# A change to a kernel

A Trainium2 kernel in raw Bass. Each change is traced through the code before it is run; then its result is given, and at the end why.

## The inputs

From the reference program:

~~~python
D_MODEL = 2048
BATCH = 1
SEQ = 256
DEPTH = 1
ATTN_WIDTH = D_MODEL // 2
SSM_WIDTH = D_MODEL - ATTN_WIDTH
HEAD_DIM = 128
N_HEADS = ATTN_WIDTH // HEAD_DIM
ROT_DIM = HEAD_DIM // 4
ROPE_THETA = 500000.0
DILATED_PATTERNS = ((128, 1), (512, 4), (2048, 16))
ATT_BLOCK = 128
SSM_GROUP = 16
N_SSM_GROUPS = SSM_WIDTH // SSM_GROUP
SSM_STATE = 64
DT_MIN = 1e-3
DT_MAX = 1e-1
D_FF = -(-8 * D_MODEL // (3 * 256)) * 256
IN_WIDTH = 3 * ATTN_WIDTH + SSM_WIDTH
RMS_EPS = 1e-6
N_MEM = 256
LRU_WIDTH = D_MODEL
LRU_BLOCKS = 16
LRU_BLOCK_DIM = LRU_WIDTH // LRU_BLOCKS
CONV_WIDTH = 4
LRU_C = 8.0
N_Q_HEADS = 16
N_KV_HEADS = 4
Q_GROUP = N_Q_HEADS // N_KV_HEADS
WINDOW = 128
BLOCK = 128
N_X_HEADS = 4
X_HEAD_DIM = D_MODEL // N_X_HEADS
D_FF_2 = 4 * D_MODEL
N_BRANCH = 3
ROPE_THETA_2 = 10000.0
EPS = 1e-6
SPLITS = (LRU_WIDTH, LRU_WIDTH, N_Q_HEADS * HEAD_DIM, N_KV_HEADS * HEAD_DIM,
          N_KV_HEADS * HEAD_DIM, N_X_HEADS * X_HEAD_DIM, N_BRANCH * D_MODEL)
def setup_inputs(seed=0):
    out = dict(first_inputs(seed))
    for name, value in second_inputs(seed + 1).items():
        if name != "x":
            out[name + "_2"] = value
    return out
def setup_inputs(seed=0):
    import zlib
    import numpy as np
    out = dict(_drawn_inputs(seed))
    spreads = {}
    factors = {'norm1_g': 5.095,
     'a_re': 200.0,
     'log_dt': 2.679,
     'b_re': 12.067,
     'b_im': 12.04,
     'c_re': 11.556,
     'c_im': 12.088,
     'b_glu': 8.0,
     'norm2_g': 2.972,
     'norm_mem_2': 6.925,
     'br_f_2': 200.0,
     'bi_f_2': 190.862,
     'br_b_2': 200.0,
     'bi_b_2': 193.295,
     'attn_sink_2': 176.576,
     'conv_b_2': 8.0,
     'wr_f_2': 4.773,
     'wi_f_2': 2.736,
     'wr_b_2': 4.746,
     'wi_b_2': 2.699,
     'a_im': 3.06,
     'w_br_attn_2': 3.225}
    for name, (base, spread) in spreads.items():
        noise = np.random.default_rng([zlib.crc32(name.encode()), seed]).standard_normal(out[name].shape)
        drawn = base * np.exp(spread * noise) if base else spread * noise
        out[name] = __import__('jax').numpy.asarray(drawn.astype(out[name].dtype))
    for name, factor in factors.items():
        out[name] = (out[name] * factor).astype(out[name].dtype)
    return out
~~~

## The kernel

This version passes the check below. Parts that the changes do not touch are left out, as marked.

~~~python
import math
from contextlib import ExitStack
import numpy as np
import concourse.bass as bass
from concourse import mybir
D = 2048
T = 256
P = 128
KT = D // P
AW = 1024
HD = 128
H1 = AW // HD
# ... lines 13 to 35 left out
class At:
    def __init__(self, reg, k, c):
        self.reg, self.k, self.c = reg, k, c
    def __call__(self, mul=1, add=0):
        c = mul * self.c + add
        if self.reg is None:
# ... lines 42 to 52 left out
def wait(eng, sem, value):
    if not isinstance(value, int) or value > 0:
        eng.wait_ge(sem, value)
def ix(value, n=1):
    return slice(value, value + n) if isinstance(value, int) else bass.ds(value, n)
class Gemm:
    bodies_before = evacs_before = 0
    def __init__(self, w, bodies, unroll=1, blocks=1):
        self.w, self.bodies, self.unroll, self.blocks = w, bodies, unroll, blocks
        self.kt = w.shape[3] // GC
        self.first, self.evacs = Gemm.bodies_before, Gemm.evacs_before
# ... lines 64 to 78 left out
def program(nc, A, out):
# ... lines 80 to 94 left out
    lru_in, lru_gate = Gemm(A["w_lru_in"], 4), Gemm(A["w_lru_gate"], 4)
    in_q2 = Gemm(A["w_in_q2"], 4)
    in_k2, in_v2 = Gemm(A["w_in_k2"], 1), Gemm(A["w_in_v2"], 1)
    in_qm = Gemm(A["w_in_qm"], 4)
# ... lines 99 to 102 left out
    stages += [lru_in, lru_gate, in_q2, in_k2, in_v2, in_qm] + branches + [out2] + [g for pair in ffn2 for g in pair]
    ctx = ExitStack()
    with ctx:
# ... lines 106 to 118 left out
        Q2 = sb("late", [P, 4096])
        WK = sb("work", [P, 4096])
# ... lines 121 to 126 left out
        rms = sb("rms", [P, 2, T])
# ... lines 128 to 137 left out
        def vec(name, a=0, n=None):
            start, size = VEC[name]
            n = size - a if n is None else n
            return vecs[:, start + a:start + a + n] if isinstance(a, int) else vecs[:, bass.ds(a + start, n)]
        def view(buf, at, shape):
            n = int(np.prod(shape))
            v = buf[:, at:at + n]
            return v if len(shape) == 1 else v.rearrange("p (a b) -> p a b", b=shape[1])
        q2, wk = Q2, WK
        fcyc, kcyc, acyc = view(q2, 0, [T]), view(q2, 256, [T]), view(q2, 512, [T])
        sin_t = [view(q2, 768 + 512 * n, [T]) for n in range(2)]
        cos_t = [view(q2, 1024 + 512 * n, [T]) for n in range(2)]
        prod_c, prod_s = view(q2, 1792, [2, T]), view(q2, 2304, [2, T])
        state_g = view(q2, 2816, [2, T])
        state_h = [view(q2, 3328, [2, T]), masks[:, 1, :].rearrange("p (a t) -> p a t", a=2)]
        state_h += [gate_rows[:, n, :].rearrange("p (a t) -> p a t", a=2) for n in range(2)]
        c_stage = view(wk, 2816, [2, P])
        qk_rot, rot_tmp = view(wk, 0, [2, T]), view(wk, 512, [2, T])
        probs, probs_t = view(wk, 1024, [2, T]), view(wk, 1536, [2, T])
        v_stage = view(wk, 2048, [2, P])
        mem_raw = [view(wk, 0, [4, T]), view(wk, 1024, [4, T]), ZP[:, 24:28, :], ZP[:, 28:32, :]]
        b_raw = [view(q2, 0, [PAIRS, 32]), view(q2, 1024, [PAIRS, 32])]
        b_bar = [view(q2, 2048, [PAIRS, 32]), view(q2, 3072, [PAIRS, 32])]
        h_rows = H[:, :, :].rearrange("p a t -> p (a t)").rearrange("p (n d) -> p n d", n=2)
        hg_rows = Q2[:, :].rearrange("p (n d) -> p n d", n=2)
        final_row = ZP[:, KT:KT + UT, :].rearrange("p a t -> p (a t)")
        y_rows = ZP[:, 0:KT, :].rearrange("p a t -> p (a t)").rearrange("p (n d) -> p n d", n=2)
        yg_rows = ZP[:, KT:2 * KT, :].rearrange("p a t -> p (a t)").rearrange("p (n d) -> p n d", n=2)
        post_rows = [view(wk, 0, [D]), view(wk, D, [D])]
# ... lines 167 to 172 stand in the diff
        merged = ZP[:, KT:2 * KT, :].rearrange("p a t -> p (a t)").rearrange("p (n d) -> p n d", n=2)
        q_late = Q2[:, :].rearrange("p (a t) -> p a t", t=T)
        lru_xc = [view(wk, 1792 * n, [T]) for n in range(2)]
        lru_a = [view(wk, 1792 * n + 256, [2, T]) for n in range(2)]
        lru_w = [view(wk, 1792 * n + 768, [2, T]) for n in range(2)]
        lru_i = [view(wk, 1792 * n + 1280, [2, T]) for n in range(2)]
        lru_tmp = [view(wk, 3584, [2, T]), acc[:, :, :]]
        lru_weights = [masks[:, n, :].rearrange("p (m n) -> p m n", m=4) for n in range(2)]
        pos_raw, ang, ang_tmp = wk[:, 0:T], wk[:, 256:512], wk[:, 512:768]
        k2, v2 = view(wk, 0, [4, T]), view(wk, 1024, [2, 4 * P])
        q_rot, scores2 = view(wk, 2048, [T]), view(wk, 2304, [2, T])
        probs2_t, v2_stage = view(wk, 2816, [2, T]), view(wk, 3328, [2, P])
        probs2 = view(wk, 3584, [2, T])
        qm_stage, mk, mv = view(wk, 0, [4, T]), view(wk, 1024, [4, T]), view(wk, 2048, [4, GC])
        m_probs, m_probs_t = view(wk, 3072, [2, T]), view(wk, 3584, [2, T])
        values = ZP[:, 3 * UT:4 * UT, :].rearrange("p a t -> p (a t)").rearrange("p (k c) -> p k c", k=2)
        by_head = ZP[:, :, :].rearrange("p (a b) t -> p b a t", b=H1)
        def heads(h, first, n):
            v = by_head[:, ix(h()), first:first + n, :]
            return v.rearrange("p b a t -> p (b a) t") if n > 1 else v.rearrange("p b a t -> p (b a t)")
        def v_head(h):
            return values[:, :, ix(h(HD), HD)]
# ... lines 195 to 205 left out
        evac = [sem(f"evac{n}") for n in range(2)]
# ... lines 207 to 215 left out
        hi_done, lo_done, mm_done = sem("hi_done"), sem("lo_done"), sem("mm_done")
# ... lines 217 to 229 left out
        k_cos, k_roped, mkv_in, qm_staged = sem("k_cos"), sem("k_roped"), sem("mkv_in"), sem("qm_staged")
# ... lines 231 to 233 left out
        u_done, scans_done, dirs_summed, lru_y = sem("u_done"), sem("scans_done"), sem("dirs_summed"), sem("lru_y")
# ... lines 235 to 243 left out
        half_done, scaled, silu_scaled = sem("half_done"), sem("scaled"), sem("silu_scaled")
# ... lines 245 to 252 left out
        def parts_loaded(eng, q, i):
            wait(eng, bu_done, q(4, i - 1))
            step = in_scratch[ix(q()), 32 * i:32 * i + 32]
# ... lines 256 to 260 left out
        def _(sp):
            sp.dma_start(vecs[:, :], A["vecs"]).then_inc(vecs_in, 16)
            first_tile = {in_qk: 0, in_v: 2, mem_k: 3, mem_v: 5}
            def next_parts(g, b, j):
                q, half = b.halved().plus(first_tile[g]), b.c % 2
                if j == 2 and g is in_qk and b() == 0:
# ... lines 267 to 269 left out
                elif j == 1 and not (g is in_qk and b() == 0):
                    parts_loaded(sp, q, 2 * half + 1)
                if j == 5:
                    parts_loaded(sp, q.plus(half), 2 - 2 * half)
            for g in stages:
                if g is mem_k:
                    sp.wait_ge(late_out, 32)
                for b, _ in g.stretches(sp, peel=g in (in_u, in_qk, out_attn)):
                    for j in range(SLOTS):
                        if g is in_u and b() == 0 and j < 4:
                            sp.dma_start(H[:, 4 * j:4 * j + 4, :], A["x"][:, 4 * j:4 * j + 4, :]).then_inc(x_in[j], 16)
                        wait(sp, lo_done, b(SLOTS, SLOTS * g.first + j - RING + 1))
                        sp.dma_start(RAW[:, j % RING:j % RING + 1, 0:g.kt * GC],
                                     g.w[ix(b(2, j // UNITS)), j % UNITS].rearrange("a p n -> p a n"))\
# ... lines 284 to 286 left out
                        if g is out_attn and j % 4 == 2 and 2 * b() + j // 4 < 3:
                            parts_loaded(sp, At(None, 0, 7), 2 * b() + j // 4 + 1)
                        if g in branches and j == 4 and b.c % 2 == 0:
                            wait(sp, evac[1], b(1, g.evacs - 1))
                            sp.dma_start(bias_row[:, :], A["gate_bias_rows"][ix(b.halved()(1, 4 * branches.index(g)))]
# ... lines 292 to 298 left out
        def _(pe):
            def first_of(b):
                return isinstance(b(), int) and b() == 0
            def rows(g, b, j, operands, squared=False, rows_before=False):
# ... lines 303 to 305 left out
                if i == 0 and first_of(block.plus(-(block.c % 2))) and not rows_before:
                    pe.wait_ge(evac[block()], g.evacs)
                elif i == 0:
                    wait(pe, evac[0], block(1, g.evacs - 1))
                    wait(pe, evac[1], block(1, g.evacs - 1))
# ... lines 311 to 326 left out
            def units(g, b, j, operands, tokens_out=False, rows_before=False):
                wait(pe, lo_done, b(SLOTS, SLOTS * g.first + j + 1))
                per = UNITS // g.blocks
                group, i = b.times(g.blocks).plus(j // (2 * per)), j % per
                p = j // per % 2
                if i == 0 and rows_before and j < UNITS:
                    pe.wait_ge(evac[0], g.evacs - 1 + p)
                    pe.wait_ge(evac[1], g.evacs - 1 + p)
                elif i == 0:
                    wait(pe, evac[p], group(1, g.evacs))
                xh, xl, off = operands
                for n in range(2):
                    for k in range(g.kt):
                        kk = off + i * g.kt + k
                        first, end = i == 0 and k == 0, i == per - 1 and k == g.kt - 1
                        o = GP[:, 2 * p + n, 0:T]
                        if tokens_out:
                            cols = slice(k * GC, (k + 1) * GC)
                            wh, wl = HI[:, j % RING, cols], LO[:, j % RING, cols]
                            ah, al = xh[:, kk, n * P:(n + 1) * P], xl[:, kk, n * P:(n + 1) * P]
                            pe.matmul(o, ah, wh, start=first, stop=False)
                            pe.matmul(o, al, wh, start=False, stop=False)
                            mm = pe.matmul(o, ah, wl, start=False, stop=end)
                        else:
                            cols = slice(k * GC + n * P, k * GC + (n + 1) * P)
                            wh, wl = HI[:, j % RING, cols], LO[:, j % RING, cols]
                            pe.matmul(o, wh, xh[:, kk, :], start=first, stop=False)
                            pe.matmul(o, wh, xl[:, kk, :], start=False, stop=False)
                            mm = pe.matmul(o, wl, xh[:, kk, :], start=False, stop=end)
                mm.then_inc(mm_done, 1)
            def unit_pairs(g, b, j, rows_before):
                p = j // UNITS
                wait(pe, lo_done, b(SLOTS, SLOTS * g.first + j + 1))
                if j % UNITS == 0 and rows_before:
                    pe.wait_ge(evac[0], g.evacs - 1 + p)
                    pe.wait_ge(evac[1], g.evacs - 1 + p)
                elif j % UNITS == 0:
                    wait(pe, evac[p], b(1, g.evacs))
                for k in range(g.kt):
                    kk = (j % UNITS) * g.kt + k
                    first, end = j % UNITS == 0 and k == 0, j % UNITS == UNITS - 1 and k == g.kt - 1
                    for n in range(2):
                        cols = slice(k * GC + n * P, k * GC + (n + 1) * P)
                        pe.matmul(GP[:, 2 * p + n, :], HI[:, j % RING, cols], XS[:, kk, :, :].rearrange("p a t -> p (a t)"),
                                  start=first, stop=False)
                    for n in range(2):
                        cols = slice(k * GC + n * P, k * GC + (n + 1) * P)
                        mm = pe.matmul(GP[:, 2 * p + n, 0:T], LO[:, j % RING, cols], XS[:, kk, 0, :], start=False, stop=end)
                mm.then_inc(mm_done, 1)
# ... lines 376 to 391 left out
            def ssm(slot, b, q0):
                q, half = b.halved().plus(q0), b.c % 2
# ... lines 394 to 425 left out
            def rows_spread(n):
                pe.wait_ge(row_diag, n + 1)
                pe.matmul(bank_a[:, 0, :], ones[:, :], rms[:, 1, :], start=True, stop=True).then_inc(row_spread, 1)
# ... lines 429 to 436 left out
            def residual_turned(c, before, source):
                if before:
                    pe.wait_ge(hg_done, c + 1)
                else:
                    pe.wait_ge(evac[0], out_ssm.evacs + c + 1)
                    pe.wait_ge(evac[1], out_ssm.evacs + c + 1)
# ... lines 443 to 454 left out
            for b, _ in in_u.stretches(pe, peel=True):
                for j in range(SLOTS):
# ... lines 457 to 463 left out
                    units(in_u, b, j, x)
            for b, _ in in_qk.stretches(pe, peel=True):
                for j in range(SLOTS):
                    ssm(j, b, 0)
                    units(in_qk, b, j, x)
# ... lines 469 to 473 left out
            for b, _ in mem_k.stretches(pe, peel=True):
                for j in range(SLOTS):
# ... lines 476 to 479 left out
                    units(mem_k, b, j, u, rows_before=first_of(b))
# ... lines 481 to 486 left out
            for b, _ in out_attn.stretches(pe, peel=True):
                for j in range(SLOTS):
# ... lines 489 to 497 left out
                    rows(out_attn, b, j, x, rows_before=True)
            ssm_out(q7)
            for b, _ in glu.stretches(pe, peel=True):
                for j in range(SLOTS):
                    if j < 2:
                        pe.wait_ge(yl_done, (1, 3)[j])
                    units(glu, b, j, (XH, XL, UT), rows_before=True)
# ... lines 505 to 512 left out
            for n, (up, down) in enumerate(ffn1):
                for b, _ in up.stretches(pe, peel=True):
                    for j in range(SLOTS):
                        if n == 0 and first_of(b):
# ... lines 517 to 522 left out
                        unit_pairs(up, b, j, rows_before=first_of(b))
# ... lines 524 to 543 left out
            for b, _ in lru_in.stretches(pe, peel=True):
                for j in range(SLOTS):
                    if first_of(b):
                        if j == 1:
                            residual_turned(3, 4, hg_rows)
                        if j < 4:
# ... lines 550 to 556 stand in the diff
                    lru(j, b, 0)
                    units(lru_gate, b, j, x)
            for b, _ in in_q2.stretches(pe, peel=False):
                for j in range(SLOTS):
                    lru(j, b, 4)
                    units(in_q2, b, j, x)
# ... lines 563 to 572 stand in the diff
                    if slot == 4 * n + 2:
                        wait(pe, rope_done, h(1, H1 + 1))
                        wait(pe, masked, h(1, H1))
                        kv = k2[:, ix(b.halved()()), :].rearrange("p a t -> p (a t)")
                        for t in range(2):
# ... lines 578 to 599 left out
            def memory(slot, b):
                h, half = b.halved(), b.c % 2
                if slot == 6 and half == 0:
# ... lines 603 to 609 left out
                if slot == 3 and half == 1:
# ... lines 611 to 616 left out
                if slot == 5 and half == 1:
# ... lines 618 to 634 left out
            for n, g in enumerate(branches):
                for b, _ in g.stretches(pe, peel=True):
                    for j in range(SLOTS):
# ... lines 638 to 649 left out
                        rows(g, b, j, u if b.c % 2 else x, rows_before=n > 0)
            for b, _ in out2.stretches(pe, peel=True):
                for j in range(SLOTS):
# ... lines 653 to 656 left out
                    rows(out2, b, j, x, squared=True, rows_before=True)
# ... lines 658 to 667 left out
            for n, (up, down) in enumerate(ffn2):
                for b, _ in up.stretches(pe, peel=True):
                    for j in range(SLOTS):
                        if n == 0 and first_of(b):
                            if j == 0:
                                pe.wait_ge(y_sq, 8)
                                pe.wait_ge(evac[1], up.evacs)
# ... lines 675 to 680 left out
                            if j == 7:
                                pe.wait_ge(z_diag, 1)
                                pe.wait_ge(pre_lo, 4)
                                pe.matmul(bank_a[:, 0, :], ones[:, :], rms[:, 1, :], start=True, stop=True).then_inc(z_row, 1)
                        unit_pairs(up, b, j, rows_before=first_of(b))
# ... lines 686 to 699 left out
        def stream(eng, g, split, late, events, tail=None):
            for b, _ in g.stretches(eng, peel=True):
                for j in range(SLOTS):
                    split(g, b, j)
                    if j >= LAG:
                        events(j - LAG, b)
                    elif isinstance(b(), int) and b() == 0:
                        if late:
                            late[0](SLOTS - LAG + j, late[1])
                        if j == LAG - 1 and tail:
                            tail()
                    else:
                        events(SLOTS - LAG + j, b.before())
            return events, At(None, 0, g.bodies - 1)
        @block.scalar
        def _(act):
# ... lines 716 to 720 left out
            def upper(g, b, j):
# ... lines 722 to 733 left out
            def nothing(slot, b):
# ... lines 735 to 769 left out
            def in_u_events(slot, b):
# ... lines 771 to 776 left out
                if slot == 0 and b() == 1:
                    act.wait_ge(evac[1], in_u.evacs + 1)
# ... lines 779 to 827 left out
            def upper_out(h):
                wait(act, pv_done, h(1, 1))
                act.activation(XH[:, ix(h()), :], bank_a[:, 0:1, :], ACT.Copy).then_inc(oh_done, 1)
            def qk_events(slot, b):
                ssm(slot, b, 0)
                if b() == 0 and slot == 0:
                    act.wait_ge(evac[1], in_u.evacs + 2)
# ... lines 835 to 849 left out
            def mem_out(scratch, g, p, b):
                wait(act, evac[p], b(1, g.evacs + 1))
                act.dma_start(scratch[ix(b(2, p))].rearrange("a p k t -> p (a k) t"), mem_stage[p]).then_inc(memkv_out[p], 16)
# ... lines 853 to 890 left out
            def glu_events(slot, b):
                gidx, half = slot // 2, slot // 4
# ... lines 893 to 898 left out
                if slot in (3, 7):
                    act.wait_ge(gated, half + 1)
                    act.activation(UH[:, 4 * half:4 * half + 4, :], ZP[:, UT + 4 * half:UT + 4 * half + 4, :], ACT.Copy)\
                       .then_inc(gh_done, 1)
            late = stream(act, glu, upper, late, glu_events, tail=gelu_y)
# ... lines 904 to 913 left out
            def out_ssm_events(slot, b):
                if slot == 7:
                    for n in range(2):
                        act.wait_ge(evac[n], out_ssm.evacs + b() + 1)
# ... lines 918 to 922 left out
            late = stream(act, out_ssm, upper, late, blocks(out_ssm_events))
            act.wait_ge(ol_done, H1)
            act.dma_start(pos_raw.bitcast(i32), A["positions"]).then_inc(pos_in, 16)
            def half_out(g, b, slot, dst):
                wait(act, mm_done, b(SLOTS, SLOTS * g.first + slot + 1))
                p = slot // 4
                act.activation(dst, GP[:, 2 * p:2 * p + 2, T:2 * T], ACT.Copy).then_inc(half_done, 1)
            def gated_upper(b, first):
                wait(act, act_gated, b(1, first + 1))
                act.activation(UH[:, ix(b(2), 2), :], ZP[:, 6:8, :], ACT.Copy).then_inc(act_hi, 1)
            def up_events(g, first):
                def f(slot, b):
# ... lines 935 to 939 left out
                    if slot in (3, 7):
                        half_out(g, b, slot, ZP[:, 8:10, :])
# ... lines 942 to 951 left out
            def last_down_events(slot, b):
                if slot == 7:
                    for n in range(2):
                        act.wait_ge(evac[n], ffn1[2][1].evacs + b() + 1)
# ... lines 956 to 970 left out
            done = 0
            for n, (up, down) in enumerate(ffn1):
                late = stream(act, up, upper, late, up_events(up, done), tail=last_residual_hi if n == 0 else None)
                late = stream(act, down, upper, late, down_after(up, done, last_down_events if n == 2 else nothing),
                              tail=(second_constants, lru_constants, None)[n])
                done += up.bodies
# ... lines 977 to 988 left out
            def gelu_gate(b):
                wait(act, evac[0], b(1, lru_gate.evacs))
                wait(act, evac[1], b(1, lru_gate.evacs))
                t = gr[:, ix(b(4, -4), 4), :]
                act.activation(t, t, ACT.Gelu_apprx_tanh).then_inc(gr_done, 1)
            def lru(slot, b, before):
                c = b.plus(before)
                if slot == 3:
                    for n in range(2):
                        wait(act, lru_mm, c(2, n + 1))
                        wait(act, scans_done, c(2, n - 1))
# ... lines 1000 to 1004 left out
                if slot == 4:
                    wait(act, lru_y, c(2))
                    for n in range(2):
                        wait(act, sig_gates, c(2, n + 1))
                        for d in range(2):
                            ins = act.activation(lru_w[n][:, d, :], lru_a[n][:, d, :], ACT.Tanh, scale=small[:, 15, ix(c(2, 16 * d + n))])
                    ins.then_inc(gap_done, 1)
                    wait(act, gap_done, c(1, 1))
                    for n in range(2):
                        for d in range(2):
                            ins = act.activation(lru_a[n][:, d, :], lru_a[n][:, d, :], ACT.Exp, scale=small[:, 16, ix(c(2, 16 * d + n))])
# ... lines 1016 to 1025 left out
                if slot == 1 and isinstance(b(), int) and b() == 0:
                    gelu_gate(At(None, 0, 4))
                lru(slot, b, 4)
            def qm_events(slot, b):
                if slot == 5:
# ... lines 1031 to 1043 stand in the diff
                for n in range(2):
                    h = b.times(2).plus(-n)
                    if isinstance(h(), int) and not 0 <= h() < 16:
                        continue
                    if slot == 4 - 4 * n:
# ... lines 1049 to 1057 left out
                    if slot == 7 - 4 * n:
                        wait(act, pv_done, h(1, H1 + 1))
                        act.activation(q_late[:, ix(h()), :], bank_b[:, 0:1, :], ACT.Copy).then_inc(oh_done, 1)
            def v2_head(b, n):
                kv = b.halved() if n == 0 or b.c % 2 else b.plus(-2).halved()
                return v2[:, :, ix(kv(HD), HD)]
            def gates(n, slot, b):
                if slot == 5 and body_before(b, n):
                    (b, n) = body_before(b, n)
                    if b.c % 2 == 0:
                        for t in range(2):
                            wait(act, evac[t], b(1, branches[n].evacs + 1))
                        act.activation(gate_rows[:, :, :], gate_rows[:, :, :], ACT.Sigmoid).then_inc(gate_sig, 1)
            def memory(slot, b):
                h, half = b.halved(), b.c % 2
                if slot == 4 and half == 0:
                    wait(act, scores_done, h(1, HEADS))
                    act.activation(qm_stage[:, :, :], qm[:, ix(h(4), 4), :], ACT.Copy).then_inc(qm_staged, 1)
                if slot == 0 and half == 1:
# ... lines 1077 to 1081 left out
                if slot == 3 and half == 1:
                    wait(act, pt_done, h(1, HEADS + 1))
                    act.activation(m_probs_t[:, :, :], bank_a[:, :, :], ACT.Copy).then_inc(pt_copied, 1)
                if slot == 5 and half == 1:
                    wait(act, pv_done, h(1, HEADS + 1))
                    act.activation(qm[:, ix(h(4, 2), 2), :], bank_y[:, :, :], ACT.Copy)
                    act.activation(qm[:, ix(h(4), 2), :], bank_b[:, :, :], ACT.Copy).then_inc(oh_done, 1)
# ... lines 1089 to 1122 left out
            late = stream(act, branches[0], upper, late, branch_events(0))
            late = stream(act, branches[1], upper, late, branch_events(1), tail=operand(0, q_late, UH))
            late = stream(act, branches[2], upper, late, branch_events(2), tail=operand(1, qm, UH))
            def squares_of(g, source, before):
                def f(slot, b):
                    if g is out2 and slot == 2 and b() == 0:
                        merged_chunk(3)
                    if g is out2 and slot == 5 and b() == 3:
                        act.activation(row_cols[:, 2:3], consts[:, 0:1], ACT.Sqrt, bias=consts[:, 0:1])
                    if slot == 7:
                        for done, n in enumerate((1, 0) if g is out2 else (0, 1)):
                            src = source(b, n)
                            wait(act, y_sq, before + 2 * b() + done)
# ... lines 1136 to 1138 left out
            def in_bank(b, n):
                if n == 1:
                    act.wait_ge(mm_done, SLOTS * (out2.first + b() + 1))
                else:
                    act.wait_ge(evac[0], out2.evacs + b() + 1)
                return GP[:, 2 * (b() % 2) + n, :]
            def in_rows(b, n):
                act.wait_ge(evac[n], ffn2[3][1].evacs + b() + 1)
                return y_rows[:, n, 512 * b():512 * b() + 512]
            late = stream(act, out2, upper, late, squares_of(out2, in_bank, 0))
# ... lines 1149 to 1168 left out
            def squared_upper(b, p, first):
                wait(act, scaled, b(2, done + first + p + 1))
                act.activation(up_square, up_space, ACT.Square).then_inc(up_sq, 1)
                wait(act, up_sq, b(2, first + p + 1))
                act.activation(UH[:, ix(b(4, 2 * p), 2), :], up_square, ACT.Copy).then_inc(up_hi, 1)
# ... lines 1174 to 1197 left out
        def _(dve):
# ... lines 1199 to 1211 left out
            def row(v):
                return v.unsqueeze(1).to_broadcast([P, 2, T])
# ... lines 1214 to 1278 left out
            def input_roots(n):
                dve.wait_ge(in_root, n + 1)
                dst = (rms_col[:, 0, :], row_cols[:, 6:8])[n]
                link(dve.reciprocal(dst, row_cols[:, 4 * n + 2:4 * n + 4]))
                dve.wait_ge(ident_in, 16)
                diagonal(dst).then_inc(row_diag, 1)
            def scaled_out(g, b, slot, dst):
                o = taken(g, b, slot)
                dve.tensor_tensor(dst, o, row(rms[:, 0, :]), ALU.mult).then_inc(evac[slot // 4], 1)
# ... lines 1288 to 1322 left out
            def rotate_in(s, par):
# ... lines 1324 to 1327 left out
                dve.tensor_tensor(prod_s, bank_b[:, :, :], row(sin_t[par]), ALU.mult).then_inc(pq_done, 1)
            def scan_and_rotate_out(s, par):
# ... lines 1330 to 1336 left out
                dve.tensor_tensor(prod_s, state_g, row(sin_t[par]), ALU.mult).then_inc(pq2_done, 1)
# ... lines 1338 to 1354 left out
            def attention(slot, h):
                if slot == 3 and not (isinstance(h(), int) and h() == 0):
                    lower_out(h.before())
                if slot == 1:
# ... lines 1359 to 1363 left out
                    dve.tensor_tensor(qk_rot, qk, row(cos_sin[:, 0, :]), ALU.mult).then_inc(qk_sin, 1)
# ... lines 1365 to 1475 left out
            def glu_events(slot, b):
                if slot in (3, 7):
                    half = slot // 4
                    dve.wait_ge(evac[1], glu.evacs + half + 1)
                    t, y = slice(UT + 4 * half, UT + 4 * half + 4), slice(4 * half, 4 * half + 4)
                    dve.tensor_tensor(ZP[:, t, :], ZP[:, t, :], ZP[:, y, :], ALU.mult).then_inc(gated, 1)
                    dve.wait_ge(gh_done, half + 1)
# ... lines 1483 to 1498 left out
            def halves_added(b, slot, halves, dst, half):
                p = slot // 4
                wait(dve, half_done, b(2, halves + p + 1))
                dve.tensor_tensor(dst, GP[:, 2 * p:2 * p + 2, 0:T], half, ALU.add).then_inc(evac[p], 1)
            def product(g, b, first):
                wait(dve, evac[1], b(1, g.evacs + 1))
                wait(dve, silu_scaled, b(1, first + 1))
                dve.tensor_tensor(ZP[:, 6:8, :], ZP[:, 6:8, :], ZP[:, 4:6, :], ALU.mult).then_inc(act_gated, 1)
            def gated_lower(b, first):
                wait(dve, act_hi, b(1, first + 1))
                dve.tensor_tensor(UL[:, ix(b(2), 2), :], ZP[:, 6:8, :], UH[:, ix(b(2), 2), :].bitcast(f32),
                                  ALU.subtract).then_inc(act_lo, 1)
            def up_events(g, first):
                def f(slot, b):
# ... lines 1513 to 1519 left out
                    if slot in (3, 7):
                        halves_added(b, slot, 2 * first, ZP[:, 2 + slot - 3:4 + slot - 3, :], ZP[:, 8:10, :])
                    if slot == 4:
                        if early:
                            spread_copied(2)
                        wait(dve, evac[0], b(1, g.evacs + 1))
                        dve.tensor_tensor(ZP[:, 2:4, :], ZP[:, 2:4, :], row(rms[:, 0, :]), ALU.mult).then_inc(scaled, 1)
                    if slot == 6:
                        wait(dve, silu_done, b(1, first + 1))
                        dve.tensor_tensor(ZP[:, 4:6, :], ZP[:, 4:6, :], row(rms[:, 0, :]), ALU.mult).then_inc(silu_scaled, 1)
# ... lines 1530 to 1542 left out
            def last_down_events(slot, b):
                if isinstance(b(), int) and b() == 0:
                    last_of_up(slot, ffn1[2][0], ffn1[0][0].bodies + ffn1[1][0].bodies)
                if slot == 7:
# ... lines 1547 to 1550 left out
                    for n in range(2):
                        dve.wait_ge(evac[n], ffn1[2][1].evacs + b() + 1)
# ... lines 1553 to 1587 left out
            done = 0
            for n, (up, down) in enumerate(ffn1):
                late = stream(dve, up, lower, late, up_events(up, done), tail=last_residual_lower if n == 0 else None)
                late = stream(dve, down, lower, late, last_down_events if n == 2 else down_events(up, down, done),
                              tail=(second_constants, lru_constants, None)[n])
                done += up.bodies
            def last_block_lower():
                residual_lower(3, 4, "mix_pre")
            def block_norms(slot):
# ... lines 1597 to 1606 left out
                if slot == 2:
                    dve.wait_ge(mix_root, 1)
                    link(dve.reciprocal(row_cols[:, 6:8], row_cols[:, 6:8]))
                    tt(rms_col[:, 0, :], row_cols[:, 6:8], row_cols[:, 2:4], ALU.mult)
                    diagonal(rms_col[:, 0, :]).then_inc(row_diag, 1)
# ... lines 1612 to 1622 stand in the diff
                    for n in range(2):
                        src = xr[:, ix(c(2, n)), :].rearrange("p a t -> p (a t)")
                        def tap(k):
                            return vec("conv_w", c(2, 16 * k + n), 1)
                        v = lru_xc[n]
# ... lines 1628 to 1641 left out
            def scans(c):
# ... lines 1643 to 1645 left out
                for n in range(2):
                    wait(dve, u_done, c(2, n + 1))
                    dve.tensor_tensor_scan(lru_w[n][:, 0, :], lru_a[n][:, 0, :], lru_i[n][:, 0, :], 0.0, ALU.mult, ALU.add)
                    dve.tensor_tensor_scan(lru_w[n][:, 1, ::-1], lru_a[n][:, 1, ::-1], lru_i[n][:, 1, ::-1], 0.0, ALU.mult, ALU.add)\
                       .then_inc(scans_done, 1)
            def lru_gate_events(slot, b):
                lru(slot, b, 0)
                if slot in (3, 7):
                    scaled_out(lru_gate, b, slot, gr[:, ix(b(4, 2 * (slot // 4)), 2), :])
            def q2_events(slot, b):
                lru(slot, b, 4)
                if slot in (3, 7):
                    scaled_out(in_q2, b, slot, q_late[:, ix(b(4, 2 * (slot // 4)), 2), :])
            def k2_events(slot, b):
                if slot == 0:
                    scans(At(None, 0, 7))
# ... lines 1662 to 1668 stand in the diff
                    dve.tensor_tensor(v2[:, :, GC * p:GC * p + GC], o, col(rms_col[:, 0, :]), ALU.mult).then_inc(evac[p], 1)
            def qm_events(slot, b):
                if slot == 5:
                    wait(dve, lru_hi, b(1, 1))
                    t = ix(b(4), 4)
                    dve.tensor_tensor(UL[:, t, :], gr[:, t, :], UH[:, t, :].bitcast(f32), ALU.subtract).then_inc(lru_lo, 1)
                if slot == 2:
                    wait(dve, evac[1], in_k2.evacs + 1)
                    k, sin = k2[:, ix(b()), :].rearrange("p a t -> p (a t)"), cos_sin[:, 1, :]
                    dve.tensor_tensor(scores2[0:64, 0, :], k[64:128], sin[64:128], ALU.mult)
                    dve.tensor_tensor(scores2[64:128, 0, :], k[0:64], sin[0:64], ALU.mult)
                    dve.tensor_tensor(scores2[:, 1, :], k, cos_sin[:, 0, :], ALU.mult).then_inc(k_cos, 1)
# ... lines 1681 to 1687 stand in the diff
                    if slot == 4 * n:
                        q, sin = q_late[:, ix(h()), :].rearrange("p a t -> p (a t)"), cos_sin[:, 1, :]
                        dve.tensor_tensor(acc[0:64, 0, :], q[64:128], sin[64:128], ALU.mult)
                        dve.tensor_tensor(acc[64:128, 0, :], q[0:64], sin[0:64], ALU.mult)
                        dve.tensor_tensor(q_rot, q, cos_sin[:, 0, :], ALU.mult).then_inc(qk_sin, 1)
# ... lines 1693 to 1718 left out
            def memory(slot, b):
                h, half = b.halved(), b.c % 2
                if slot == 6 and half == 0:
# ... lines 1722 to 1726 left out
                if slot == 1 and half == 1:
# ... lines 1728 to 1731 left out
            def gates(n, slot, b, last=False):
# ... lines 1733 to 1744 left out
                elif slot == (0 if last else 3):
                    wait(dve, gate_sig, c(1, 4 * n + 1))
                    for t in range(2):
                        dst = merged[:, t, ix(c(512), 512)] if n == 0 else gate_rows[:, t, :]
                        dve.tensor_tensor(dst, gate_rows[:, t, :], GP[:, bank + t, :], ALU.mult).then_inc(evac[t], 1)
                if slot == (1 if last else 5) and b.c % 2 and n > 0:
                    for t in range(2):
                        wait(dve, evac[t], b(1, branches[n].evacs + 1))
                    m = merged[:, :, ix(c(512), 512)]
# ... lines 1754 to 1828 left out
            def sum_root():
                dve.wait_ge(z_root, 1)
                link(dve.reciprocal(row_cols[:, 6:8], row_cols[:, 6:8]))
                for n in range(2):
                    ins = dve.tensor_tensor(rms[:, 1, n * P:(n + 1) * P], ident[:, :], row_cols[:, 6 + n:7 + n].to_broadcast([P, P]), ALU.mult)
                ins.then_inc(z_diag, 1)
            def up2_events(g, first):
                def f(slot, b):
                    if slot == 2 and first == 0 and isinstance(b(), int) and b() == 0:
                        sum_root()
                    if slot == 1 and not (isinstance(b(), int) and b() == 0):
                        clipped(g, b.before(), 1)
# ... lines 1841 to 1847 stand in the diff
                    if slot == 5:
                        clipped(g, b, 0)
                    if slot == 7:
                        squared_lower(b, 0, first)
                return f
            def clipped(g, b, p):
                wait(dve, evac[p], b(1, g.evacs + 1))
                dve.scalar_tensor_tensor(up_space, up_space, 0.0, row(rms[:, 0, :]), ALU.max, ALU.mult).then_inc(scaled, 1)
            def squared_lower(b, p, first):
                wait(dve, up_hi, b(2, first + p + 1))
                t = ix(b(4, 2 * p), 2)
                dve.tensor_tensor(UL[:, t, :], up_square, UH[:, t, :].bitcast(f32), ALU.subtract).then_inc(up_lo, 1)
            def down2_events(g, n, up):
                def f(slot, b):
# ... lines 1862 to 1865 left out
                    if slot == 7:
# ... lines 1867 to 1873 left out
                        if n == 3:
                            if b() == 0:
                                dve.wait_ge(z_sq, 2)
                            for t in range(2):
                                dve.wait_ge(evac[t], g.evacs + b() + 1)
# ... lines 1879 to 1881 left out
            late = stream(dve, lru_in, lower, late, lru_in_events, tail=last_block_lower)
            late = stream(dve, lru_gate, lower, late, lru_gate_events)
            late = stream(dve, in_q2, lower, late, q2_events)
            late = stream(dve, in_k2, lower, late, k2_events)
            late = stream(dve, in_v2, lower, late, v2_events)
            late = stream(dve, in_qm, lower, late, qm_events)
# ... lines 1888 to 1890 left out
            late = stream(dve, branches[2], lower, late, branch_events(2), tail=operand(1, qm, UH, UL))
# ... lines 1892 to 1901 left out
        def _(pool):
# ... lines 1903 to 1911 left out
            def cycles(s):
                pool.tensor_tensor(fcyc, steps[:, :], small[:, 6, ix(s())].to_broadcast([P, T]), ALU.mult).then_inc(cyc_half, 1)
                wait(pool, cyc_half, s(1, 1))
                pool.tensor_tensor(kcyc, fcyc, consts[:, 2:3].to_broadcast([P, T]), ALU.add).then_inc(cyc_done, 1)
            def pair(q, i, last=False, last_but_one=False):
# ... lines 1917 to 1921 left out
                if i == 0 and not (isinstance(q(), int) and q() == 0):
                    pool.dma_start(c_stage[:, :, :], A["c_re_im"][ix(q())].rearrange("a p k n -> p (a k) n")).then_inc(cs_in, 16)
# ... lines 1924 to 1946 left out
            def lru(c, gelus, last=False):
# ... lines 1948 to 1950 left out
                if not last:
                    for n in range(2):
                        wait(pool, lru_mm, c(2, n + 1))
                        pool.dma_start(lru_weights[n], A["w_lru_gates"][ix(c(2, 2 + n))].rearrange("a p m n -> p (a m) n"))\
# ... lines 1955 to 1958 left out
                for n in range(2):
                    wait(pool, scans_done, c(2, n + 1))
                    pool.tensor_tensor(lru_w[n][:, 0, :], lru_w[n][:, 0, :], lru_w[n][:, 1, :], ALU.add).then_inc(dirs_summed, 1)
                for n in range(2):
                    wait(pool, dirs_summed, c(2, n + 1))
                    wait(pool, gr_done, gelus)
                    y = gr[:, ix(c(2, n)), :].rearrange("p a t -> p (a t)")
# ... lines 1966 to 2003 left out
def laid_out(i):
# ... lines 2005 to 2047 left out
    for name, (_, n) in VEC.items():
        if name == "sink":
            cols.append(np.broadcast_to(i["attn_sink_2"][0][None, :], (P, n)))
        elif name == "freq":
            half = HD // 2
# ... lines 2053 to 2096 left out
~~~

## The check

Each version is built for the chip and then run in the instruction-level simulator with its race detector on. The run must end, and the outputs must be finite and agree with the reference within bounds. A version can fail by a data race, a semaphore race, a deadlock, NaN or inf, wrong values, a read of memory that it has not written, or a refusal by the build. The simulator fills memory that was never written with NaN and refuses most reads of bytes that still belong to an earlier tile.

## Change 1, to the kernel above

~~~diff
--- before.py
+++ after.py
@@ -167,6 +167,7 @@
         stage_rows = ZP[:, 8:24, :].rearrange("p a t -> p (a t)").rearrange("p (n d) -> p n d", n=2)
         mem_stage = [view(wk, 3072, [2, T]), view(wk, 3584, [2, T])]
         up_space = masks[:, 1, :].rearrange("p (a t) -> p a t", a=2)
+        second_half = view(wk, 2048, [2, T])
         up_half, up_square = view(wk, 0, [2, T]), view(wk, 512, [2, T])
         xr, gr = ZP[:, 0:KT, :], ZP[:, KT:2 * KT, :]
         qm = ZP[:, 0:KT, :]
@@ -550,7 +551,7 @@
                             pe.wait_ge(res_lo, 4 + j + 1)
                         if j == 6:
                             root_spread(1)
-                    units(lru_in, b, j, x, rows_before=first_of(b))
+                    unit_pairs(lru_in, b, j, rows_before=first_of(b))
             pe.wait_ge(row_copied, 2)
             for b, _ in lru_gate.stretches(pe, peel=False):
                 for j in range(SLOTS):
@@ -563,10 +564,13 @@
             for g in (in_k2, in_v2):
                 for b, _ in g.stretches(pe, peel=True):
                     for j in range(SLOTS):
-                        units(g, b, j, x, tokens_out=g is in_v2)
+                        if g is in_k2:
+                            unit_pairs(g, b, j, rows_before=False)
+                        else:
+                            units(g, b, j, x, tokens_out=True)
             for b, _ in in_qm.stretches(pe, peel=True):
                 for j in range(SLOTS):
-                    units(in_qm, b, j, x)
+                    unit_pairs(in_qm, b, j, rows_before=False)
             def local(slot, b):
                 for n in range(2):
                     h = b.times(2).plus(n)
@@ -1031,13 +1035,22 @@
                     wait(act, lru_y, 16)
                     t = ix(b(4), 4)
                     act.activation(UH[:, t, :], gr[:, t, :], ACT.Copy).then_inc(lru_hi, 1)
+                if slot in (3, 7):
+                    half_out(in_qm, b, slot, second_half)
             def lru_in_events(slot, b):
                 if isinstance(b(), int) and b() == 0:
                     block_roots(slot)
+                if slot in (3, 7):
+                    half_out(lru_in, b, slot, second_half)
+            def k2_events(slot, b):
+                if slot == 3:
+                    act.wait_ge(scans_done, 16)
+                if slot in (3, 7):
+                    half_out(in_k2, b, slot, second_half)
             late = stream(act, lru_in, upper, late, lru_in_events, tail=last_block_hi)
             late = stream(act, lru_gate, upper, late, lru_gate_events)
             late = stream(act, in_q2, upper, late, q2_events)
-            late = stream(act, in_k2, upper, late, nothing)
+            late = stream(act, in_k2, upper, late, k2_events)
             late = stream(act, in_v2, upper, late, nothing)
             late = stream(act, in_qm, upper, late, qm_events)
             def local(slot, b):
@@ -1612,11 +1625,15 @@
                 if slot == 3:
                     spread_copied(3)
                     dve.memset(small[:, 23, 5:6], 0.0).then_inc(row_copied, 2)
+            def halves_scaled(g, b, slot, halves, dst):
+                halves_added(b, slot, halves, dst, second_half)
+                wait(dve, evac[slot // 4], b(1, g.evacs + 1))
+                dve.tensor_tensor(dst, dst, row(rms[:, 0, :]), ALU.mult)
             def lru_in_events(slot, b):
                 if isinstance(b(), int) and b() == 0:
                     block_norms(slot)
                 if slot in (3, 7):
-                    scaled_out(lru_in, b, slot, xr[:, ix(b(4, 2 * (slot // 4)), 2), :])
+                    halves_scaled(lru_in, b, slot, 2 * done, xr[:, ix(b(4, 2 * (slot // 4)), 2), :])
             def lru(slot, b, before):
                 c = b.plus(before)
                 if slot == 0:
@@ -1662,7 +1679,7 @@
                 if slot == 3:
                     dve.wait_ge(lru_y, 16)
                 if slot in (3, 7):
-                    scaled_out(in_k2, b, slot, k2[:, 2 * (slot // 4):2 * (slot // 4) + 2, :])
+                    halves_scaled(in_k2, b, slot, 2 * done + 8, k2[:, 2 * (slot // 4):2 * (slot // 4) + 2, :])
             def v2_events(slot, b):
                 if slot in (3, 7):
                     o, p = taken(in_v2, b, slot), slot // 4
@@ -1681,7 +1698,7 @@
                     wait(dve, k_cos, b(1, 1))
                     dve.tensor_tensor(k, scores2[:, 0, :], scores2[:, 1, :], ALU.add).then_inc(k_roped, 1)
                 if slot in (3, 7):
-                    scaled_out(in_qm, b, slot, qm[:, ix(b(4, 2 * (slot // 4)), 2), :])
+                    halves_scaled(in_qm, b, slot, 2 * done + 10, qm[:, ix(b(4, 2 * (slot // 4)), 2), :])
             def local(slot, b):
                 for n in range(2):
                     h = b.times(2).plus(n)
@@ -1841,7 +1858,7 @@
                     if slot == 3 and not (isinstance(b(), int) and b() == 0):
                         squared_lower(b.before(), 1, first)
                     if slot in (3, 7):
-                        halves_added(b, slot, 2 * done + first, up_space, up_half)
+                        halves_added(b, slot, 2 * done + 18 + first, up_space, up_half)
                     if slot == 4 and first == 0 and isinstance(b(), int) and b() == 0:
                         dve.wait_ge(z_row, 1)
                         link(dve.tensor_copy(rms[:, 0, :], bank_a[:, 0, :]))
~~~

### Trace

1. The diff, in order.
- A new name `second_half = view(wk, 2048, [2, T])`: WK columns 2048..2559, 512 fp32 per partition.
- PE: `lru_in`, `in_k2` and `in_qm` go from `units` to `unit_pairs`. These fill GP banks 2p+n over all 512 columns. `in_v2` keeps `units`.
- ACT: `half_out` at slots 3 and 7 for the three GEMMs, writing `second_half` and incrementing `half_done`. `k2_events` adds a wait on `scans_done` at 16.
- DVE: `halves_scaled` replaces `scaled_out`. It adds the halves, increments `evac`, then scales `dst` in place.
- The `ffn2` count base goes from `2 * done + first` to `2 * done + 18 + first`.

2. Operands. `unit_pairs` writes `GP[:, 2 * p + n, :]`, 2T = 512 fp32 = 2048 bytes, one bank. The moving operand `XS[:, kk, :, :]` flattened is 512 columns. The LO product goes to 0:T with `start=False`, after a `start=first` matmul on the same bank. `half_out` copies T:2T of two banks, and `halves_added` has one PSUM input and one SBUF input. These are legal, and the HI×high, HI×low and LO×high products are all present.

3. Do the `half_done` counts match? `lru_in` has 4 bodies, two halves each: 8, from base `2*done`. `in_k2` has 1 body: 2, base `2*done + 8`. `in_qm` has 4 bodies: 8, base `2*done + 10`. The total is 18, and `ffn2` starts at `2*done + 18`. For `in_qm` b=0 slot 3 the wait is 2*done+11; for b=3 slot 7 it is 6 + 2*done+10+1+1 = 2*done+18. The counts close. ACT and DVE both visit the slots in stream order, so there is no count deadlock here.

4. Aliases of `second_half` in the LRU phase. `lru_a[1]` is `view(wk, 1792 + 256, [2, T])`: 2048..2559, exactly the same bytes. LRU chunks 0..7 run beside `lru_gate` and `in_q2`, after the `lru_in` events on DVE and ACT. Chunk 7's scans run in DVE `k2_events` slot 0. Does ACT overwrite `lru_a[1]` at `in_k2` slot 3 before that scan reads it? ACT first does `act.wait_ge(scans_done, 16)`; eight chunks give two increments each, so 16 covers the last scan. That question closes.

5. Reuse of the single buffer. ACT writes it at slot s after `mm_done` for slot s. That matmul waited for `lo_done` of slot s, which follows DVE `split(s)`. In `stream`, event e runs after split e + LAG, so split s follows events up to s - 1 - LAG. A write at slot 7 is behind the read at slot 3 if LAG <= 3, and a write at the next slot 3 (11 in running count) is behind the read at slot 7 by the same bound. LAG's value is in omitted lines; it is at least 1, since `j == LAG - 1` is used for the tail. This reuse cannot be faulted from the printed lines.

6. Aliases during `in_qm`. The attention layout is live: `k2` at 0..1023, `v2` at 1024..2047, `q_rot` at 2048..2303, and `scores2 = view(wk, 2304, [2, T])` at 2304..2815. Therefore `scores2[:, 0, :]`, columns 2304..2559, is the same memory as `second_half[:, 1, :]`. `q_rot` belongs to `local`, which comes later.

7. Who touches `scores2` within `in_qm`? DVE `qm_events` slot 2 writes `scores2[0:64, 0, :]` and `scores2[64:128, 0, :]`, then after `wait(dve, k_cos, b(1, 1))` reads it in `tensor_tensor(k, scores2[:, 0, :], scores2[:, 1, :], ALU.add).then_inc(k_roped, 1)`. The line numbering puts the add directly under the slot 2 block. One slot later ACT executes `half_out(in_qm, b, 3, second_half)`.

8. Is ACT's slot 3 write ordered with DVE's slot 2 work? For b=0, ACT waits `mm_done` at 8*in_qm.first + 4. PE slot 3 needs `lo_done` for slot 3, given at DVE split 3. DVE event 2 runs after split 2 + LAG, that is split 3 or later, so it is behind the increment that releases PE. By the rule of step 5, the write is behind events only up to 2 - LAG, at most 1. Event 2 is outside.

9. Other paths to that order. PE slot 0 waits `evac[0]`, whose needed increment is the previous group's slot 3; slot 3 itself has no evac wait. The RAW ring: SP's load of slot j waits `lo_done` for j - RING + 1, so ACT at upper 3 + LAG implies only lower slot 3 + LAG - RING, earlier than the split before event 2. The new ACT lines wait on neither `k_cos` nor `k_roped`. The body of `upper` is left out, but HI reuse concerns matmuls and lower splits of earlier ring entries, none of which carries event 2 of the same body.

10. The reverse direction: DVE slot 2 waits `evac[1]` at in_k2.evacs+1 and `k_cos`, and nothing from ACT's slot 3. `half_done` is waited on only in event 3, after `scores2` has been written. So ACT may store the half-products first, and DVE then overwrites their second chunk with rotated keys; or ACT overwrites `scores2` between its write and the add. Bodies 1, 2 and 3 repeat this: for b=1, ACT is released at 8*(first+1)+4, still before event 2 of body 1. Neither order is enforced.

11. Remaining place: `halves_scaled` increments `evac` in the add, before the in-place scale. The k2 reader at `in_qm` slot 2 waits on that `evac[1]`, not on the scale. The scale has no semaphore. The Trainium skill's VectorE page states that same-engine read-after-write is not made safe by DRAIN; intervening DVE instructions lie between here, so this is a secondary exposure and of the same class.

12. Weighing. The counts, banks and LRU alias hold. The `in_qm` overlap of `second_half` with `scores2` at WK columns 2304..2559 is between two engines without an ordering path in either direction. Wrong values would be its consequence, but the race detector should meet the unordered pair first. The forecast is a data race, between ACT's half copy and DVE's key rotation.

Verdict before the run: it fails with a data race (chance of passing: 4 in 100).

### Result

The version failed with a data race.

~~~text
RaceCondition: Single-core race (core 0)
WRITE(work) without proper synchronization with prior op READ(work) which is DVE instruction #1415, but this WRITE is only synchronized with DVE instructions through #1409.
Prior Instruction I-22824 : DVE TensorTensor wait:S[k_cos]>=1 out=[dt.float32@work_set:[[4096, 128], [1, 256]]] in=[dt.float32@work_set+2304:[[4096, 128], [1, 256]], dt.float32@work_set+2560:[[4096, 128], [1, 256]]] op=AluOpType.add  update:S[k_roped]++1
Current Instruction I-18385 : ACT Activation wait:S[mm_done]>=556 out=[dt.float32@work_set+2048:[[4096, 128], [1, 512]]] in=[dt.float32@gemm_psum_set+256:[[2048, 128], [512, 2], [1, 256]], 0, 1, 0] func=ActivationFunctionType.Copy  update:S[half_done]++1
~~~

## Trying a fix

Steps 6 to 10 found this fault. The prior READ is the add #1415 with `k_cos` at 1, body 0, on columns 2304 to 2815; the WRITE is ACT's slot 3 half copy at `mm_done` 556, on 2048 to 2559. ACT must wait for `k_roped`.

~~~diff
--- before.py
+++ after.py
@@ -1037,4 +1037,5 @@
                     act.activation(UH[:, t, :], gr[:, t, :], ACT.Copy).then_inc(lru_hi, 1)
                 if slot in (3, 7):
+                    wait(act, k_roped, b(1, 1))
                     half_out(in_qm, b, slot, second_half)
             def lru_in_events(slot, b):
~~~

`k_roped` reaches b + 1 at DVE's slot 2 add, so both half copies of the body follow it. DVE's next write of `scores2` follows its `half_done` wait at slot 7. The add needs no ACT event from slot 3 on, so no cycle appears. The remaining risks are an unseen earlier increment of `k_roped`, and the in-place scale, which follows its `evac` increment; `qm` is read much later, after waits on later DVE work. Chance of passing: 85 in 100.

The patched version passed the check.

The run confirms that waiting for `k_roped` orders the WK reuse; the patched version was not run on a chip. The patch cures the fault and gives up only ACT's freedom to copy before the add; slot 7's wait is redundant. "ACT must wait" is too strong, since a view for `in_qm` over columns that are not live in that phase could also do. That `qm` "is read much later" rests partly on left-out lines, and this run did not test it alone.

## Why change 1 failed

The deciding rule, from the code and the message, is that a write by one engine over bytes that another engine reads must be ordered with that read, in this kernel by one wait or by a chain of waits. Before the change `scaled_out` kept the `in_qm` evacuation on DVE, with no half copy in WK.

A chip can be harmed too: the Trainium skill's architecture page says engines run in parallel and synchronize only through semaphores. Actual chip timing was not run.

The trace in hindsight. Steps 6 to 8 decided it, and the message confirms both columns and instructions.

Step 10 says `half_done` "is waited on only in event 3". `halves_added` also waits for it in event 7, so twice per body. That does not order slot 3's write after slot 2's read, but it does order the next body's write of `scores2` after both half copies.

Step 11 calls the scale "a secondary exposure and of the same class". It is DVE to DVE, and the skill's VectorE page says one intervening DVE operation removes the measured staleness; `in_v2` events intervene. The patched version keeps this scale after the `evac` increment and passes the check, which settles nothing about the chip.

Step 5 left the reuse within one GEMM open on LAG, and step 9 rested partly on left-out lines (`upper`, RING). The message settles step 9; the patched version raised no complaint about step 5's reuse.

To carry over. When a new scratch view is shared by several GEMM phases, check its columns against the live views of each phase separately. For each overlap, trace whether the writer's wait reaches the other engine's trailing event, and not merely the split that runs before it.
